# Rework of the SSD decay-matrix construction in a two-layer hybrid kernel: segment differences, exponential, masking, and where the step size is applied

A Trainium2 kernel in Tile, reviewed for correctness before it was run.

## The reference

~~~python
import math
import jax, jax.numpy as jnp
from jax import lax
import numpy as np
D_MODEL = 1024
BATCH = 1
SEQ = 256
DEPTH = 2
ATT_HEAD_DIM = 64
ATT_HEADS = D_MODEL // ATT_HEAD_DIM
ATT_WIDTH = ATT_HEADS * ATT_HEAD_DIM
ROT_DIM = ATT_HEAD_DIM // 4
ROPE_THETA = 500000.0
MOBA_BLOCK = 256
MOBA_TOPK = 3
MOBA_Q_CHUNK = 16
SSM_EXPAND = 2
D_INNER = SSM_EXPAND * D_MODEL
SSM_HEAD_DIM = 64
SSM_HEADS = D_INNER // SSM_HEAD_DIM
SSM_GROUPS = 8
SSM_STATE = 128
SSM_CONV = 4
SSM_CHUNK = 256
XBC_DIM = D_INNER + 2 * SSM_GROUPS * SSM_STATE
D_FF = 4 * D_MODEL
ALPHA = (2 * DEPTH) ** 0.25
BETA = (8 * DEPTH) ** -0.25
LN_EPS = 1e-5
RMS_EPS = 1e-5
IN_SPLITS = (ATT_WIDTH, ATT_WIDTH, ATT_WIDTH, D_INNER, XBC_DIM, SSM_HEADS, D_MODEL, D_MODEL)
IN_WIDTH = sum(IN_SPLITS)
kernel_name = 'moba_ssd_gated_hybrid_deepnorm'
def _split(a, sizes):
    offsets = [int(o) for o in np.cumsum(sizes)[:-1]]
    return jnp.split(a, offsets, axis=-1)
def _pad_seq(t, s_pad):
    widths = [(0, 0)] * t.ndim
    widths[1] = (0, s_pad - t.shape[1])
    return jnp.pad(t, widths)
def layer_norm(x, g, b):
    xf = x.astype(jnp.float32)
    mu = xf.mean(-1, keepdims=True)
    var = jnp.square(xf - mu).mean(-1, keepdims=True)
    return ((xf - mu) * lax.rsqrt(var + LN_EPS) * g.astype(jnp.float32) + b.astype(jnp.float32)).astype(x.dtype)
def partial_rope(t, positions):
    half = ROT_DIM // 2
    inv_freq = ROPE_THETA ** (-jnp.arange(0, ROT_DIM, 2, dtype=jnp.float32) / ROT_DIM)
    ang = positions.astype(jnp.float32)[..., None] * inv_freq
    cos = jnp.cos(ang)[:, :, None, :]
    sin = jnp.sin(ang)[:, :, None, :]
    tf = t.astype(jnp.float32)
    x1, x2 = tf[..., :half], tf[..., half:ROT_DIM]
    out = jnp.concatenate([x1 * cos - x2 * sin, x2 * cos + x1 * sin, tf[..., ROT_DIM:]], axis=-1)
    return out.astype(t.dtype)
def moba_attention(q, k, v):
    bsz, nh, s, hd = q.shape
    nblk = -(-s // MOBA_BLOCK)
    s_pad = nblk * MOBA_BLOCK
    pad = ((0, 0), (0, 0), (0, s_pad - s), (0, 0))
    q, k, v = jnp.pad(q, pad), jnp.pad(k, pad), jnp.pad(v, pad)
    kb = k.reshape(bsz, nh, nblk, MOBA_BLOCK, hd)
    vb = v.reshape(bsz, nh, nblk, MOBA_BLOCK, hd)
    k_mean = kb.astype(jnp.float32).mean(axis=3)
    gate = jnp.einsum('bhsd,bhnd->bhsn', q.astype(jnp.float32), k_mean)
    q_blk = jnp.arange(s_pad) // MOBA_BLOCK
    past = jnp.arange(nblk)[None, :] < q_blk[:, None]
    gate = jnp.where(past, gate, -jnp.inf)
    topk = min(MOBA_TOPK, nblk)
    _, sel = lax.top_k(gate, topk)
    nq = s_pad // MOBA_Q_CHUNK
    q_c = jnp.moveaxis(q.reshape(bsz, nh, nq, MOBA_Q_CHUNK, hd), 2, 0)
    sel_c = jnp.moveaxis(sel.reshape(bsz, nh, nq, MOBA_Q_CHUNK, topk), 2, 0)
    bi = jnp.arange(bsz)[:, None, None, None]
    hi = jnp.arange(nh)[None, :, None, None]
    scale = hd ** -0.5
    n_sel = topk * MOBA_BLOCK
    def attend(args):
        ci, qc, selc = args
        qpos = ci * MOBA_Q_CHUNK + jnp.arange(MOBA_Q_CHUNK)
        own = (ci * MOBA_Q_CHUNK) // MOBA_BLOCK
        k_sel = kb[bi, hi, selc]
        v_sel = vb[bi, hi, selc]
        k_own = lax.dynamic_index_in_dim(kb, own, axis=2, keepdims=False)
        v_own = lax.dynamic_index_in_dim(vb, own, axis=2, keepdims=False)
        s_sel = jnp.einsum('bhqd,bhqtkd->bhqtk', qc, k_sel).reshape(bsz, nh, MOBA_Q_CHUNK, n_sel)
        s_own = jnp.einsum('bhqd,bhkd->bhqk', qc, k_own)
        valid_sel = jnp.arange(topk)[None, :] < (qpos // MOBA_BLOCK)[:, None]
        valid_sel = jnp.repeat(valid_sel, MOBA_BLOCK, axis=1)
        valid_own = (own * MOBA_BLOCK + jnp.arange(MOBA_BLOCK))[None, :] <= qpos[:, None]
        valid = jnp.concatenate([valid_sel, valid_own], axis=1)
        scores = jnp.concatenate([s_sel, s_own], axis=-1).astype(jnp.float32) * scale
        probs = jax.nn.softmax(jnp.where(valid, scores, -jnp.inf), axis=-1)
        p_sel = probs[..., :n_sel].reshape(bsz, nh, MOBA_Q_CHUNK, topk, MOBA_BLOCK).astype(v.dtype)
        p_own = probs[..., n_sel:].astype(v.dtype)
        return (jnp.einsum('bhqtk,bhqtkd->bhqd', p_sel, v_sel)
                + jnp.einsum('bhqk,bhkd->bhqd', p_own, v_own))
    out = lax.map(attend, (jnp.arange(nq), q_c, sel_c))
    out = jnp.moveaxis(out, 0, 2).reshape(bsz, nh, s_pad, hd)
    return out[:, :, :s]
def causal_dwconv(u, w, bias):
    kw = w.shape[0]
    out = lax.conv_general_dilated(
        u, w[:, None, :].astype(u.dtype), window_strides=(1,), padding=[(kw - 1, 0)],
        dimension_numbers=('NWC', 'WIO', 'NWC'), feature_group_count=u.shape[-1])
    return out + bias.astype(u.dtype)
def ssd_chunked(xs, dt, a, bm, cm):
    f32 = jnp.float32
    bsz, l, h, p = xs.shape
    g, n = bm.shape[2], bm.shape[3]
    hg = h // g
    q = SSM_CHUNK
    nc = l // q
    xdt = (xs.astype(f32) * dt[..., None]).reshape(bsz, nc, q, g, hg, p)
    a_dt = (dt * a).reshape(bsz, nc, q, g, hg).transpose(0, 1, 3, 4, 2)
    a_cs = jnp.cumsum(a_dt, axis=-1)
    bc = bm.astype(f32).reshape(bsz, nc, q, g, n)
    cc = cm.astype(f32).reshape(bsz, nc, q, g, n)
    causal = jnp.tril(jnp.ones((q, q), dtype=bool))
    seg = a_cs[..., :, None] - a_cs[..., None, :]
    decay = jnp.where(causal, jnp.exp(jnp.where(causal, seg, 0.0)), 0.0)
    cb = jnp.einsum('bclgn,bcsgn->bcgls', cc, bc)
    y_diag = jnp.einsum('bcgkls,bcsgkp->bclgkp', cb[:, :, :, None] * decay, xdt)
    decay_states = jnp.exp(a_cs[..., -1:] - a_cs)
    xw = xdt * decay_states.transpose(0, 1, 4, 2, 3)[..., None]
    states = jnp.einsum('bcsgn,bcsgkp->bcgkpn', bc, xw)
    chunk_decay = jnp.exp(a_cs[..., -1])
    def step(carry, inp):
        st, dec = inp
        return carry * dec[..., None, None] + st, carry
    init = jnp.zeros((bsz, g, hg, p, n), f32)
    _, prev = lax.scan(step, init, (jnp.moveaxis(states, 1, 0), jnp.moveaxis(chunk_decay, 1, 0)))
    prev = jnp.moveaxis(prev, 0, 1)
    y_off = (jnp.einsum('bclgn,bcgkpn->bclgkp', cc, prev)
             * jnp.exp(a_cs).transpose(0, 1, 4, 2, 3)[..., None])
    return (y_diag + y_off).reshape(bsz, l, h, p)
def gated_rmsnorm(y, z, w):
    hf = y.astype(jnp.float32) * jax.nn.silu(z.astype(jnp.float32))
    hgp = hf.reshape(*hf.shape[:-1], SSM_GROUPS, D_INNER // SSM_GROUPS)
    hgp = hgp * lax.rsqrt(jnp.mean(jnp.square(hgp), axis=-1, keepdims=True) + RMS_EPS)
    return hgp.reshape(hf.shape) * w.astype(jnp.float32)
def mamba2_branch(z, xbc, dt_raw, conv_w, conv_b, dt_bias, a_log, d_skip, ssm_norm_w):
    bsz, s, _ = xbc.shape
    xbc = jax.nn.silu(causal_dwconv(xbc, conv_w, conv_b))
    xs, bm, cm = _split(xbc, (D_INNER, SSM_GROUPS * SSM_STATE, SSM_GROUPS * SSM_STATE))
    dt = jax.nn.softplus(dt_raw.astype(jnp.float32) + dt_bias.astype(jnp.float32))
    a = -jnp.exp(a_log.astype(jnp.float32))
    s_pad = -(-s // SSM_CHUNK) * SSM_CHUNK
    xh = xs.reshape(bsz, s, SSM_HEADS, SSM_HEAD_DIM)
    y = ssd_chunked(_pad_seq(xh, s_pad), _pad_seq(dt, s_pad), a,
                    _pad_seq(bm.reshape(bsz, s, SSM_GROUPS, SSM_STATE), s_pad),
                    _pad_seq(cm.reshape(bsz, s, SSM_GROUPS, SSM_STATE), s_pad))[:, :s]
    y = y + xh.astype(jnp.float32) * d_skip.astype(jnp.float32)[:, None]
    return gated_rmsnorm(y.reshape(bsz, s, D_INNER), z, ssm_norm_w).astype(xbc.dtype)
def hybrid_mixer(x, positions, w_in, conv_w, conv_b, dt_bias, a_log, d_skip, ssm_norm_w,
                 w_attn_proj, w_ssm_proj, w_out):
    bsz, s, _ = x.shape
    q, k, v, z, xbc, dt_raw, g_att, g_ssm = _split(x @ w_in, IN_SPLITS)
    heads = (bsz, s, ATT_HEADS, ATT_HEAD_DIM)
    q = partial_rope(q.reshape(heads), positions).transpose(0, 2, 1, 3)
    k = partial_rope(k.reshape(heads), positions).transpose(0, 2, 1, 3)
    v = v.reshape(heads).transpose(0, 2, 1, 3)
    att = moba_attention(q, k, v).transpose(0, 2, 1, 3).reshape(bsz, s, ATT_WIDTH)
    y_ssm = mamba2_branch(z, xbc, dt_raw, conv_w, conv_b, dt_bias, a_log, d_skip, ssm_norm_w)
    merged = (jax.nn.sigmoid(g_att) * (att @ w_attn_proj)
              + jax.nn.sigmoid(g_ssm) * (y_ssm @ w_ssm_proj))
    return merged @ w_out
def squared_relu_mlp(h, w_up, w_down):
    return jnp.square(jax.nn.relu(h @ w_up)) @ w_down
def setup_inputs(seed: int = 0) -> dict:
    key = jax.random.key(seed)
    ks = jax.random.split(key, 20)
    f32 = jnp.float32
    def nrm(k, shape, scale):
        return jax.random.normal(k, shape, f32) * scale
    x = jax.random.normal(ks[0], (BATCH, SEQ, D_MODEL), f32)
    start = jax.random.randint(ks[1], (BATCH, 1), 0, 1024)
    positions = (start + jnp.arange(SEQ)[None, :]).astype(jnp.int32)
    ln1_g = 1.0 + nrm(ks[2], (DEPTH, D_MODEL), 0.02)
    ln1_b = nrm(ks[3], (DEPTH, D_MODEL), 0.02)
    w_in = nrm(ks[4], (DEPTH, D_MODEL, IN_WIDTH), D_MODEL ** -0.5)
    conv_w = nrm(ks[5], (DEPTH, SSM_CONV, XBC_DIM), SSM_CONV ** -0.5)
    conv_b = nrm(ks[6], (DEPTH, XBC_DIM), 0.01)
    u = jax.random.uniform(ks[7], (DEPTH, SSM_HEADS), f32)
    dt0 = jnp.exp(u * (math.log(0.1) - math.log(0.001)) + math.log(0.001))
    dt_bias = dt0 + jnp.log(-jnp.expm1(-dt0))
    a_log = jnp.log(jax.random.uniform(ks[8], (DEPTH, SSM_HEADS), f32, 1.0, 16.0))
    d_skip = 1.0 + nrm(ks[9], (DEPTH, SSM_HEADS), 0.1)
    ssm_norm_w = 1.0 + nrm(ks[10], (DEPTH, D_INNER), 0.02)
    w_attn_proj = nrm(ks[11], (DEPTH, ATT_WIDTH, D_MODEL), BETA * ATT_WIDTH ** -0.5)
    w_ssm_proj = nrm(ks[12], (DEPTH, D_INNER, D_MODEL), BETA * D_INNER ** -0.5)
    w_out = nrm(ks[13], (DEPTH, D_MODEL, D_MODEL), BETA * D_MODEL ** -0.5)
    ln2_g = 1.0 + nrm(ks[14], (DEPTH, D_MODEL), 0.02)
    ln2_b = nrm(ks[15], (DEPTH, D_MODEL), 0.02)
    w_up = nrm(ks[16], (DEPTH, D_MODEL, D_FF), D_MODEL ** -0.5)
    w_down = nrm(ks[17], (DEPTH, D_FF, D_MODEL), BETA * D_FF ** -0.5)
    return {'x': x, 'positions': positions, 'ln1_g': ln1_g, 'ln1_b': ln1_b, 'w_in': w_in,
            'conv_w': conv_w, 'conv_b': conv_b, 'dt_bias': dt_bias, 'a_log': a_log,
            'd_skip': d_skip, 'ssm_norm_w': ssm_norm_w, 'w_attn_proj': w_attn_proj,
            'w_ssm_proj': w_ssm_proj, 'w_out': w_out, 'ln2_g': ln2_g, 'ln2_b': ln2_b,
            'w_up': w_up, 'w_down': w_down}
def reference(x, positions, ln1_g, ln1_b, w_in, conv_w, conv_b, dt_bias, a_log, d_skip,
              ssm_norm_w, w_attn_proj, w_ssm_proj, w_out, ln2_g, ln2_b, w_up, w_down):
    for i in range(DEPTH):
        mix = hybrid_mixer(x, positions, w_in[i], conv_w[i], conv_b[i], dt_bias[i], a_log[i],
                           d_skip[i], ssm_norm_w[i], w_attn_proj[i], w_ssm_proj[i], w_out[i])
        x = layer_norm(ALPHA * x + mix, ln1_g[i], ln1_b[i])
        x = layer_norm(ALPHA * x + squared_relu_mlp(x, w_up[i], w_down[i]), ln2_g[i], ln2_b[i])
    return x
_drawn_inputs = setup_inputs
def setup_inputs(seed=0):
    import zlib
    import numpy as np
    out = dict(_drawn_inputs(seed))
    spreads = {}
    factors = {'conv_b': 8.0, 'd_skip': 5.714, 'ssm_norm_w': 22.735, 'w_attn_proj': 3.102}
    for name, (base, spread) in spreads.items():
        noise = np.random.default_rng([zlib.crc32(name.encode()), seed]).standard_normal(out[name].shape)
        drawn = base * np.exp(spread * noise) if base else spread * noise
        out[name] = __import__('jax').numpy.asarray(drawn.astype(out[name].dtype))
    for name, factor in factors.items():
        out[name] = (out[name] * factor).astype(out[name].dtype)
    return out
~~~

## The kernel before

This version passed the check below.

Parts that the change does not touch are left out, as marked.

~~~python
import math
from collections import defaultdict
from contextlib import ExitStack
import numpy as np
import concourse.bass as bass
import concourse.tile as tile
from concourse import mybir
from concourse._compat import with_exitstack
F32 = mybir.dt.float32
F32R = mybir.dt.float32r
I32 = mybir.dt.int32
AF = mybir.ActivationFunctionType
OP = mybir.AluOpType
D = 1024
S = 256
DEPTH = 2
ALPHA = float(np.float32((2 * DEPTH) ** 0.25))
EPS = 1e-5
NEG = -1.0e30
KD = D // 128
CHUNK = 512
NP = 32 * 5 + 16 + 16
HALVES = 185
HALF = 1024
KF = 32
SLOTS = 370
LATE = 79
U_BUFS = 31
Y_BUFS = 4
LOAD_AHEAD = 8
LOW_AHEAD = 4
START = -10
SS0, SS_STRIDE = 72, 6.75
SS_AT = tuple(int(SS0 + SS_STRIDE * (2 * g + 1)) + 6 for g in range(8))
AT_S = (98, 111, 118, 125, 132, 138, 145, 152)
AT_V = (111, 125, 132, 138, 145, 152, 159, 165)
# ... lines 37 to 51 left out
def trunk(ctx: ExitStack, tc: tile.TileContext, x, xT, pos, w, pch, hp, lnp, out):
    nc = tc.nc
    PSUM = bass.MemoryType.PSUM
    consts = ctx.enter_context(tc.tile_pool(name="consts", bufs=1))
    sb = ctx.enter_context(tc.tile_pool(name="sb", bufs=1))
    ps = ctx.enter_context(tc.tile_pool(name="ps", bufs=1, space=PSUM))
    dram = ctx.enter_context(tc.tile_pool(name="dram", bufs=1, space=bass.MemoryType.DRAM))
# ... lines 59 to 64 left out
    W = {}
# ... lines 66 to 74 left out
    def u_tile(name, dt=F32, shape=(128, 2, CHUNK)):
        return sb.tile(list(shape), dt, name=name, tag="u", bufs=U_BUFS)
    def new_acc(name):
        return ps.tile([128, CHUNK], F32, name=name, tag="acc", bufs=4)
    def new_yav(name):
        return ps.tile([128, CHUNK], F32, name=name, tag="yav", bufs=2)
    def new_tmp(name):
        return ps.tile([128, CHUNK], F32, name=name, tag="tmp", bufs=2)
    raws = {}
    def pieces(key):
        return (slice(0, 512), slice(512, HALF)) if key == (0, 0) else (slice(0, HALF),)
    def load_half(key):
        L, h = key
# ... lines 88 to 90 left out
    def high_half(key):
        L, h = key
        hi = u_tile(f"whi{L}_{h}", F32R, (128, HALF))
        for c in pieces(key):
            nc.scalar.copy(out=hi[:, c], in_=raws[key][:, c])
        W[key] = hi
    def low_half(key):
# ... lines 98 to 100 left out
        for c in pieces(key):
            nc.vector.tensor_tensor(out=lo[:, c], in0=raw[:, c], in1=W[key][:, c].bitcast(F32), op=OP.subtract)
        W[key] = (W[key], lo)
    def need(L, h, s, early=None):
        low = s - LOW_AHEAD if early is None else early
        lows[low].append((L, h))
        highs[low - 2].append((L, h))
        loads[low - 2 - LOAD_AHEAD].append((L, h))
    def mm3(o, xh, xl, wh, wl, first, last):
        nc.tensor.matmul(o, xh, wh, start=first, stop=False)
        nc.tensor.matmul(o, xh, wl, start=False, stop=False)
        nc.tensor.matmul(o, xl, wh, start=False, stop=last)
    def cols(base, L, h0, src, alloc, nk=KD, outer_from=None, quiet=False):
        g = {}
        outer_from = nk if outer_from is None else outer_from
        def one(t, k):
            if "o" not in g:
# ... lines 118 to 132 left out
        for t in range(2):
            for k in range(outer_from, nk, 2):
                if t == 0:
                    need(L, h0 + k // 2, s, base - 12 + k if quiet else None)
                slots[s] = (slot, [(t, k), (t, k + 1)])
                s += 1
# ... lines 139 to 169 left out
    ident = consts.tile([128, 128], F32, name="ident")
# ... lines 171 to 173 left out
    cmask = consts.tile([128, 384], F32, name="cmask")
    amask = consts.tile([128, 384], F32, name="amask")
    mhalf = consts.tile([128, 8], F32, name="mhalf")
    ones = consts.tile([128, 128], F32R, name="ones")
    def late_consts():
# ... lines 179 to 185 left out
        nc.gpsimd.memset(mhalf, -0.5)
        nc.vector.tensor_scalar(out=ones, in0=ident, scalar1=0.0, scalar2=1.0, op0=OP.mult, op1=OP.add)
    x_tok = consts.tile([128, 2, D], F32, name="x_tok")
    def new_x(name):
        return (sb.tile([128, KD, S], F32R, name=name + "h", tag="xh", bufs=1),
                sb.tile([128, KD, S], F32R, name=name + "l", tag="xl", bufs=1))
    X = {}
# ... lines 193 to 198 left out
    def split_x(j, a=0, b=2):
        k = slice(2 * j + a, 2 * j + b)
        hi = X[0][0][:, k, :]
        nc.scalar.copy(out=hi, in_=xraw[j][:, a:b])
        nc.vector.tensor_tensor(out=X[0][1][:, k, :], in0=xraw[j][:, a:b], in1=hi.bitcast(F32), op=OP.subtract)
    def load_x_tok():
        nc.gpsimd.dma_start(out=x_tok, in_=x.rearrange("(t p) d -> p t d", p=128))
    cos2 = consts.tile([128, 2, 16], F32, name="cos2")
    sin2 = consts.tile([128, 2, 16], F32, name="sin2")
    R = {}
    def rope_load():
        R["posi"] = consts.tile([128, 2], I32, name="posi")
        nc.gpsimd.dma_start(out=R["posi"], in_=pos)
        R["invf"] = consts.tile([128, 8], F32, name="invf")
        for j in range(8):
            nc.gpsimd.memset(R["invf"][:, j:j + 1], float(np.float32(500000.0 ** (-2.0 * j / 16.0))))
        for n in ("ang", "nrev"):
            R[n] = consts.tile([128, 2, 8], F32, name=n)
    def rope_angles():
        posf = consts.tile([128, 2], F32, name="posf")
        ang, nrev, MAGIC = R["ang"], R["nrev"], 12582912.0
        nc.vector.tensor_copy(posf, R["posi"])
        for t in range(2):
            nc.vector.tensor_scalar(out=ang[:, t, :], in0=R["invf"], scalar1=posf[:, t:t + 1], scalar2=None,
                                    op0=OP.mult)
        nc.vector.tensor_scalar(out=nrev, in0=ang, scalar1=1.0 / (2.0 * math.pi), scalar2=MAGIC,
                                op0=OP.mult, op1=OP.add)
        nc.vector.tensor_scalar(out=nrev, in0=nrev, scalar1=MAGIC, scalar2=None, op0=OP.subtract)
    def rope_reduce(a, b):
        ang, nrev = R["ang"], R["nrev"]
        for p in _two_pi_pieces(8, 6)[a:b]:
            nc.vector.scalar_tensor_tensor(out=ang, in0=nrev, scalar=-p, in1=ang, op0=OP.mult, op1=OP.add)
    def rope_sin():
        ang = R["ang"]
        nc.vector.tensor_scalar(out=ang, in0=ang, scalar1=3.1415925, scalar2=-3.1415925, op0=OP.min, op1=OP.max)
        nc.scalar.activation(sin2[:, :, 8:16], ang, AF.Sin)
    def rope_cos():
        ang, nrev = R["ang"], R["nrev"]
        nc.vector.tensor_scalar(out=sin2[:, :, 0:8], in0=sin2[:, :, 8:16], scalar1=-1.0, scalar2=None, op0=OP.mult)
        nc.vector.scalar_tensor_tensor(out=nrev, in0=ang, scalar=-1.0, in1=ang, op0=OP.mult, op1=OP.min)
        nc.vector.tensor_scalar(out=nrev, in0=nrev, scalar1=math.pi / 2, scalar2=None, op0=OP.add)
        for h in range(2):
            nc.scalar.activation(cos2[:, :, 8 * h:8 * h + 8], nrev, AF.Sin)
    def split_psum(s, hi, lo, src):
        nc.scalar.copy(out=hi, in_=src)
        if s is None:
            nc.vector.tensor_tensor(out=lo, in0=src, in1=hi.bitcast(F32), op=OP.subtract)
            return
        at(s, lambda: nc.vector.tensor_tensor(out=lo, in0=src, in1=hi.bitcast(F32), op=OP.subtract))
    def new_T(name):
        return (u_tile(name + "h", F32R, (128, 4, S)), u_tile(name + "l", F32R, (128, 4, S)))
    def transpose_half(s, dst, src, t, j, name):
        tp = new_tmp(name).rearrange("p (k s) -> p k s", k=4)
        for k in range(4):
            nc.tensor.transpose(tp[:, k, :], src[:, k * 128:k * 128 + 128], ident)
        split_psum(s, dst[0][:, j:j + 4, t * 128:t * 128 + 128], dst[1][:, j:j + 4, t * 128:t * 128 + 128], tp)
    def transpose_pair(src, c, name):
        tp = new_tmp(name).rearrange("p (k s) -> p k s", k=2)
        for k in range(2):
            for t in range(2):
                nc.tensor.transpose(tp[:, k, t * 128:t * 128 + 128],
                                    src[:, t, c + k * 128:c + k * 128 + 128], ident)
        return tp
    def rstd_of(dst, src, n):
        nc.gpsimd.tensor_tensor(out=dst, in0=src, in1=mhalf[:, 0:n], op=OP.pow)
    class Norm:
# ... lines 265 to 267 left out
        def part(self, t, n, bn=True):
            if n == 0:
                self.st[t] = sb.tile([128, 2, 6], F32, name=f"{self.name}st{t}", tag="st", bufs=3)
                self.mv[t] = sb.tile([128, 4], F32, name=f"{self.name}mv{t}", tag="mv", bufs=3)
            xs = x_tok[:, t, n * CHUNK:n * CHUNK + CHUNK]
            nc.vector.scalar_tensor_tensor(out=xs, in0=xs, scalar=ALPHA, in1=self.mix(n, t),
                                           op0=OP.mult, op1=OP.add)
            if bn:
                self.bn(t, n)
        def bn(self, t, n):
            nc.vector.bn_stats(out=self.st[t][:, n, :], in_=x_tok[:, t, n * CHUNK:n * CHUNK + CHUNK])
        def stats(self, t):
            mv = self.mv[t]
            nc.vector.bn_aggr(out=mv[:, 0:2], in_=self.st[t])
            nc.vector.tensor_scalar(out=mv[:, 2:3], in0=mv[:, 1:2], scalar1=EPS, scalar2=None, op0=OP.add)
            rstd_of(mv[:, 3:4], mv[:, 2:3], 1)
        def scale(self, t, ns=(0, 1)):
            mv, gb = self.mv[t], self.gb()
            for n in ns:
                xs = x_tok[:, t, n * CHUNK:n * CHUNK + CHUNK]
                nc.vector.scalar_tensor_tensor(out=xs, in0=xs, scalar=mv[:, 0:1], in1=gb[n][:, 0, :],
                                               op0=OP.subtract, op1=OP.mult)
                nc.vector.scalar_tensor_tensor(out=xs, in0=xs, scalar=mv[:, 3:4], in1=gb[n][:, 1, :],
                                               op0=OP.mult, op1=OP.add)
                if self.final:
                    eng = nc.sync if n == 0 else nc.scalar
                    eng.dma_start(out=out[t * 128:t * 128 + 128, n * CHUNK:n * CHUNK + CHUNK], in_=xs)
        def turn(self, t, n):
            transpose_half(None, X[self.xn], x_tok[:, t, n * CHUNK:n * CHUNK + CHUNK], t, 4 * n,
                           f"{self.name}x{t}{n}")
    def load_ln(dst, L, which):
# ... lines 299 to 304 left out
    def plan_layer(L):
        B = L * SLOTS
        P = {}
        def load_params():
            P["pc"] = sb.tile([128, NP], F32, name=f"pc{L}", tag="pc", bufs=2)
            nc.gpsimd.dma_start(out=P["pc"], in_=pch[L])
            P["hp"] = sb.tile([128, 2, 32], F32, name=f"hpt{L}", tag="hpt", bufs=2)
# ... lines 312 to 315 left out
        xsrc = lambda k: (X[2 * L][0], X[2 * L][1], k)
        def gemm_ct(o, h, half, src=None, k0=None, nh=1):
            wh, wl = W[L, h]
            src = src or xsrc
            k0 = 4 * half if k0 is None else k0
            for i in range(4):
                k, c = k0 + i, (4 * half + i) * 128
# ... lines 323 to 331 left out
        def dt_evac():
            P["dtc"] = sb.tile([32, S], F32, name=f"dtc{L}", tag="csT", bufs=2)
            nc.scalar.copy(out=P["dtc"], in_=P["dtp"][0:32, 0:S])
        def dt_tok():
            dtp = new_tmp(f"dtt{L}")
# ... lines 337 to 340 left out
        def dt_softplus():
            hpt, dtp = P["hp"], P["dtp"]
            aneg = sb.tile([128, 32], F32, name=f"aneg{L}", tag="aneg", bufs=1)
            dt = sb.tile([128, 2, 32], F32, name=f"dt{L}", tag="dt", bufs=2)
            dw = sb.tile([128, 4, 64], F32, name=f"dw{L}", tag="dw", bufs=1)
            P["dt"] = dt
            dt2 = dt.rearrange("p t h -> p (t h)")
            nc.vector.tensor_tensor(out=dt, in0=dtp[:, 0:64].rearrange("p (t h) -> p t h", t=2),
                                    in1=hpt[:, 0, :].unsqueeze(1).to_broadcast([128, 2, 32]), op=OP.add)
            nc.vector.scalar_tensor_tensor(out=dw[:, 0, :], in0=dt2, scalar=-1.0, in1=dt2, op0=OP.mult, op1=OP.min)
            nc.scalar.activation(aneg, hpt[:, 1, :], AF.Exp)
            nc.scalar.activation(dw[:, 0, :], dw[:, 0, :], AF.Exp)
            nc.vector.tensor_scalar(out=aneg, in0=aneg, scalar1=-1.0, scalar2=None, op0=OP.mult)
            nc.vector.tensor_scalar(out=dw[:, 1, :], in0=dw[:, 0, :], scalar1=2.0, scalar2=None, op0=OP.add)
            nc.vector.reciprocal(out=dw[:, 1, :], in_=dw[:, 1, :])
            nc.vector.tensor_tensor(out=dw[:, 1, :], in0=dw[:, 0, :], in1=dw[:, 1, :], op=OP.mult)
            nc.vector.tensor_tensor(out=dw[:, 2, :], in0=dw[:, 1, :], in1=dw[:, 1, :], op=OP.mult)
            nc.vector.tensor_scalar(out=dw[:, 3, :], in0=dw[:, 2, :], scalar1=2.0 / 15.0, scalar2=None, op0=OP.mult)
            for j in (13, 11, 9, 7, 5, 3):
                nc.vector.scalar_tensor_tensor(out=dw[:, 3, :], in0=dw[:, 3, :], scalar=2.0 / j, in1=dw[:, 2, :],
                                               op0=OP.add, op1=OP.mult)
            nc.vector.scalar_tensor_tensor(out=dw[:, 3, :], in0=dw[:, 3, :], scalar=2.0, in1=dw[:, 1, :],
                                           op0=OP.add, op1=OP.mult)
            nc.vector.scalar_tensor_tensor(out=dt2, in0=dt2, scalar=0.0, in1=dw[:, 3, :], op0=OP.max, op1=OP.add)
            adt = sb.tile([128, 2, 32], F32, name=f"adt{L}", tag="adt", bufs=1)
            P["adt"] = adt
            nc.vector.tensor_tensor(out=adt, in0=dt, in1=aneg.unsqueeze(1).to_broadcast([128, 2, 32]), op=OP.mult)
        def dt_sums():
            adt = P["adt"]
            csp = new_tmp(f"csp{L}")
            nc.tensor.matmul(csp[0:32, 0:256], adt[:, 0, :], cmask[:, 0:256], start=True, stop=False)
            nc.tensor.matmul(csp[0:32, 128:256], adt[:, 1, :], cmask[:, 0:128], start=False, stop=True)
            csT = sb.tile([32, S], F32, name=f"csT{L}", tag="csT", bufs=2)
            nc.scalar.copy(out=csT, in_=csp[0:32, 0:256])
            P["csT"] = csT
            P["csd"] = dram.tile([32, S], F32, name=f"csd{L}", tag="csd", bufs=2)
            nc.sync.dma_start(out=P["csd"], in_=csT)
        def dt_turn():
            ctp = new_tmp(f"ctp{L}")
            for t in range(2):
                nc.tensor.transpose(ctp[:, t * 32:t * 32 + 32], P["csT"][:, t * 128:t * 128 + 128],
                                    ident[0:32, 0:32])
            cst = sb.tile([128, 2, 32], F32, name=f"cst{L}", tag="cst", bufs=2)
            nc.vector.tensor_copy(cst.rearrange("p t h -> p (t h)"), ctp[:, 0:64])
            P["cst"] = cst
        need(L, 4, B + 8)
        for half in range(2):
            slots[B + 8 + half] = (dt_slot, half)
        at(B + 10, dt_evac)
        at(B + 12, dt_tok)
        at(B + 12, dt_softplus)
        at(B + 17, dt_sums)
        at(B + 27, dt_turn)
        busy.update(B + i for i in (12, 17, 27))
        XB = B + 10
        cacc, c4s = {}, {}
        def conv_slot(i, half):
            if half == 0:
                cacc[i] = new_acc(f"acc_x{L}_{i}")
            gemm_ct(cacc[i][:, 0:S], 5 + i, half)
        def conv_taps(i, first):
            if i % 4 == 0 and first:
                c4s[i // 4] = u_tile(f"cv{L}_{i // 4}", shape=(128, 4, S))
            pc, c, o = P["pc"], c4s[i // 4][:, i % 4, :], cacc[i][:, 0:S]
            q = i * 5
            if first:
                nc.scalar.activation(c, o, AF.Identity, scale=pc[:, q + 3:q + 4], bias=pc[:, q + 4:q + 5])
                return
            for j in range(3):
                d = 3 - j
                nc.vector.scalar_tensor_tensor(out=c[:, d:S], in0=o[:, 0:S - d], scalar=pc[:, q + j:q + j + 1],
                                               in1=c[:, d:S], op0=OP.mult, op1=OP.add)
        def conv_silu(b):
            nc.scalar.activation(c4s[b], c4s[b], AF.Silu)
        xs_t, cbm = {}, {}
        def xs_turn(b, t):
            if t == 0:
                xs_t[b] = u_tile(f"xs{L}{b}")
            tp = new_tmp(f"xtp{L}{b}{t}")
            for i in range(4):
                nc.tensor.transpose(tp[:, i * 128:i * 128 + 128], c4s[b][:, i, t * 128:t * 128 + 128], ident)
            nc.scalar.copy(out=xs_t[b][:, t, :], in_=tp)
        def cb_make(g):
            c4 = c4s[4 + g // 2]
            bt, ct = c4[:, 2 * (g % 2), :], c4[:, 2 * (g % 2) + 1, :]
            cp = new_tmp(f"cbp{L}{g}")
            nc.tensor.matmul(cp[:, 0:256], bt[:, 0:128], ct, start=True, stop=True)
            nc.tensor.matmul(cp[:, 256:384], bt[:, 128:256], ct[:, 128:256], start=True, stop=True)
            cbm[g] = sb.tile([128, 384], F32, name=f"cb{L}{g}", tag="cb", bufs=8)
            nc.vector.tensor_tensor(out=cbm[g], in0=cp[:, 0:384], in1=cmask, op=OP.mult)
        for i in range(32):
            need(L, 5 + i, XB + 2 * i)
            for half in range(2):
                slots[XB + 2 * i + half] = (conv_slot, i, half)
            at(XB + 2 * i + 2, conv_taps, i, True)
            at(XB + 2 * i + 3, conv_taps, i, False)
        for b in range(8):
            r = XB + 8 * b + 8
            at(r + 2, conv_silu, b)
            for j in range(2):
                if b < 4:
                    at(res(r + 7 + j), xs_turn, b, j)
                else:
                    at(res(r + 5 + j), cb_make, 2 * (b - 4) + j)
        T = {}
        def qk_evac(which, c, f):
            tk = T[which + "s", c] = u_tile(f"{which}s{L}{c}")
            for t in range(2):
                nc.scalar.copy(out=tk[:, t, :], in_=f.tile[t])
        def qk_rope(which, c):
            tk = T[which + "s", c]
            rt = sb.tile([128, 2, 8, 16], F32, name=f"{which}r{L}{c}", tag="rope", bufs=1)
            t4 = tk.rearrange("p t (h d) -> p t h d", h=8)
            for o in range(2):
                nc.vector.tensor_tensor(
                    out=rt[:, :, :, 8 * o:8 * o + 8], in0=t4[:, :, :, 8 - 8 * o:16 - 8 * o],
                    in1=sin2[:, :, 8 * o:8 * o + 8].unsqueeze(2).to_broadcast([128, 2, 8, 8]), op=OP.mult)
            a = t4[:, :, :, 0:16]
            nc.vector.tensor_tensor(out=a, in0=a, in1=cos2.unsqueeze(2).to_broadcast([128, 2, 8, 16]), op=OP.mult)
            nc.vector.tensor_tensor(out=a, in0=a, in1=rt, op=OP.add)
        def qk_turn(which, c, j):
            if j == 0:
                T[which, c] = u_tile(f"{which}T{L}{c}", shape=(128, 4, S))
            tp = transpose_pair(T[which + "s", c], 256 * j, f"{which}tp{L}{c}{j}")
            eng = nc.scalar.copy if j == 0 else nc.vector.tensor_copy
            eng(out=T[which, c][:, 2 * j:2 * j + 2, :], in_=tp)
        def v_evac(c, f):
            T["v", c] = u_tile(f"v{L}{c}")
            for t in range(2):
                nc.scalar.copy(out=T["v", c][:, t, :], in_=f.tile[t])
        for c in range(2):
            for i, which in enumerate("qkv"):
# ... lines 473 to 475 left out
                cols(base, L, 37 + 4 * (j - 1) if j else 0, xsrc, f,
                     outer_from=0 if (j == 0 and L) else None, quiet=True)
                if which == "v":
                    at(base + 8, v_evac, c, f)
# ... lines 480 to 504 left out
        for d, name, base, h0, n, func in ((zs, "z", B + 114, 57, 4, AF.Silu), (ga, "ga", B + 146, 73, 2, AF.Sigmoid),
                                           (gs, "gs", B + 162, 81, 2, AF.Sigmoid)):
            for b in range(n):
                banks = [ct_bank(base, h0, 4 * b + 2 * j, 4 * b + 2 * j + 2, name, None) for j in range(2)]
                at(base + 8 * b + 8, act_evac, d, b, banks, func, name)
        G = {}
# ... lines 511 to 520 left out
        def at_mask(h, sp):
            e = sb.tile([128, 384], F32, name=f"pe{L}_{h}", tag="e15", bufs=4)
            nm = sb.tile([128, 6], F32, name=f"nm{L}_{h}", tag="nm", bufs=3)
            for t, (a, b) in enumerate(((0, 128), (128, 384))):
                nc.vector.tensor_tensor_reduce(out=e[:, a:b], in0=sp[:, a:b], in1=amask[:, a:b], scale=-0.125,
                                               scalar=3.0e38, op0=OP.add, op1=OP.min, accum_out=nm[:, t:t + 1])
            G["e", h], G["nm", h] = e, nm
        def at_exp(h):
            e, nm = G["e", h], G["nm", h]
            for t, (a, b) in enumerate(((0, 128), (128, 384))):
                nc.scalar.activation(e[:, a:b], e[:, a:b], AF.Exp, scale=-1.0, bias=nm[:, t:t + 1],
                                     accum_out=nm[:, 2 + t:3 + t])
        def at_norm(h):
            e, nm = G["e", h], G.pop(("nm", h))
            nc.vector.reciprocal(out=nm[:, 4:6], in_=nm[:, 2:4])
            for t, (a, b) in enumerate(((0, 128), (128, 384))):
                nc.vector.tensor_scalar(out=e[:, a:b], in0=e[:, a:b], scalar1=nm[:, 4 + t:5 + t], scalar2=None,
                                        op0=OP.mult)
        def at_turn(h):
            e = G.pop(("e", h))
            tp = new_tmp(f"pt{L}_{h}")
            for i in range(3):
                nc.tensor.transpose(tp[:, i * 128:i * 128 + 128], e[:, i * 128:i * 128 + 128], ident)
            pt = sb.tile([128, 384], F32, name=f"pts{L}_{h}", tag="pt", bufs=2)
            nc.scalar.copy(out=pt, in_=tp[:, 0:384])
            G["pt", h] = pt
        def at_av(p):
            g = p // 2
            if p % 2 == 0:
                G["av", g] = new_yav(f"av{L}{g}").rearrange("p (k s) -> p k s", k=2)
            av = G["av", g][:, p % 2, :]
            for t, (a, b) in enumerate(((0, 256), (256, 384))):
                for i in range(2):
                    h = 2 * p + i
                    hs = slice((h % 8) * 64, (h % 8) * 64 + 64)
                    nc.tensor.matmul(av[64 * i:64 * i + 64, 128 * t:256], T["v", h // 8][:, t, hs],
                                     G["pt", h][:, a:b], start=(t == 0), stop=(t == 1))
            for i in range(2):
                G.pop(("pt", 2 * p + i))
        def at_out(s, g):
            if g % 2 == 0:
                attT[g // 2] = new_T(f"attT{L}{g // 2}")
            r = slice(2 * (g % 2), 2 * (g % 2) + 2)
            split_psum(s, attT[g // 2][0][:, r, :], attT[g // 2][1][:, r, :], G.pop(("av", g)))
        def at_pair(p):
            s = B + AT_S[p]
            at(s, at_scores, p)
            for i in range(2):
                at(s + 1 + i, at_exp, 2 * p + i)
                at(s + 2 + i, at_norm, 2 * p + i)
            v = B + AT_V[p]
            r = v - 5
            for i in range(2):
                r = res(r)
                at(r, at_turn, 2 * p + i)
                r += 1
            assert r < v
            at(v, at_av, p)
            if p % 2 == 1:
                at(v + 1, at_out, v + 1, p // 2)
        E = {}
        yT = {}
        def ss_load(p):
            E["pb", p] = sb.tile([128, 2, S], F32, name=f"pb{L}_{p}", tag="pb", bufs=2)
            nc.sync.dma_start(out=E["pb", p].rearrange("p i s -> p (i s)"),
                              in_=P["csd"][2 * p:2 * p + 2, :].rearrange("h s -> (h s)").partition_broadcast(128))
        def ss_seg(p):
            pb = E.pop(("pb", p))
            e = sb.tile([128, 2, 384], F32, name=f"ev{L}_{p}", tag="e3", bufs=3)
            cst = P["cst"]
            for i in range(2):
                h = 2 * p + i
                for t in range(2):
                    nc.vector.tensor_scalar(out=e[:, i, 256 * t:256 + 128 * t], in0=pb[:, i, 128 * t:256],
                                            scalar1=cst[:, t, h:h + 1], scalar2=0.0,
                                            op0=OP.subtract, op1=OP.min)
            E[p] = e
        def ss_exp(p):
            nc.scalar.activation(E[p], E[p], AF.Exp)
        def ss_mask(p):
            e, dt, cb = E[p], P["dt"], cbm[p // 2]
            for i in range(2):
                h = 2 * p + i
                for t in range(2):
                    r = slice(256 * t, 256 + 128 * t)
                    nc.vector.scalar_tensor_tensor(out=e[:, i, r], in0=e[:, i, r], scalar=dt[:, t, h:h + 1],
                                                   in1=cb[:, r], op0=OP.mult, op1=OP.mult)
        def ss_y(p):
            g = p // 2
            if p % 2 == 0:
                E["yp", g] = new_yav(f"yp{L}{g}").rearrange("p (k s) -> p k s", k=2)
            yp, e, xt = E["yp", g][:, p % 2, :], E.pop(p), xs_t[p // 4]
            for t in range(2):
                for i in range(2):
                    hs = slice((2 * (p % 4) + i) * 64, (2 * (p % 4) + i) * 64 + 64)
                    nc.tensor.matmul(yp[64 * i:64 * i + 64, 128 * t:256], xt[:, t, hs],
                                     e[:, i, 256 * t:256 + 128 * t], start=(t == 0), stop=(t == 1))
        def ss_sum(g):
            y = sb.tile([128, 2, S], F32, name=f"y{L}{g}", tag="y", bufs=Y_BUFS)
            yp = E.pop(("yp", g))
            for k in range(2):
                ct = 2 * g + k
                nc.vector.scalar_tensor_tensor(out=y[:, k, :], in0=c4s[ct // 4][:, ct % 4, :],
                                               scalar=P["pc"][:, 176 + ct:177 + ct], in1=yp[:, k, :],
                                               op0=OP.mult, op1=OP.add)
            E["y", g] = y
        def ss_gate(g):
            y = E["y", g]
            k = 2 * (g % 2)
            nc.vector.tensor_tensor(out=y, in0=y, in1=zs[g // 2][:, k:k + 2, :], op=OP.mult)
        def ss_square(g):
            E["sq", g] = sb.tile([128, 2, S], F32, name=f"sq{L}{g}", tag="sq", bufs=1)
            nc.scalar.activation(E["sq", g], E["y", g], AF.Square)
        def ss_add(g):
            sq = E["sq", g]
            nc.vector.tensor_tensor(out=sq[:, 0, :], in0=sq[:, 0, :], in1=sq[:, 1, :], op=OP.add)
        def ss_sq_high(g):
            E["sh", g] = sb.tile([128, 2, S], F32R, name=f"sh{L}{g}", tag="sh", bufs=1)
            nc.scalar.copy(out=E["sh", g][:, 0, :], in_=E["sq", g][:, 0, :])
        def ss_sq_low(g):
            sh = E["sh", g]
            nc.vector.tensor_tensor(out=sh[:, 1, :], in0=E.pop(("sq", g))[:, 0, :], in1=sh[:, 0, :].bitcast(F32),
                                    op=OP.subtract)
        def ss_mean(g):
            tp = new_tmp(f"sqp{L}{g}")
            sh = E.pop(("sh", g))
            for j in range(2):
                nc.tensor.matmul(tp[:, 0:S], ones, sh[:, j, :], start=(j == 0), stop=(j == 1))
            r = sb.tile([128, S], F32, name=f"rs{L}{g}", tag="rs", bufs=1)
            rc = sb.tile([128, 8], F32, name=f"rc{L}{g}", tag="rc", bufs=2)
            nc.vector.transpose(r, tp[:, 0:S])
            nc.vector.tensor_scalar(out=rc, in0=r.rearrange("p (b r) -> p b r", b=8)[:, :, 0],
                                    scalar1=1.0 / 256.0, scalar2=EPS, op0=OP.mult, op1=OP.add)
            rstd_of(rc, rc, 8)
            E["rs", g], E["rc", g] = r, rc
        def ss_rstd(g):
            nc.vector.transpose(E["rs", g].rearrange("p (b r) -> p b r", b=8),
                                E.pop(("rc", g)).unsqueeze(2).to_broadcast([128, 8, 32]))
        def ss_scale(g):
            y, r = E["y", g], E.pop(("rs", g))
            for k in range(2):
                ct = 2 * g + k
                nc.vector.scalar_tensor_tensor(out=y[:, k, :], in0=y[:, k, :],
                                               scalar=P["pc"][:, 160 + ct:161 + ct], in1=r,
                                               op0=OP.mult, op1=OP.mult)
        def ss_high(g):
            if g % 2 == 0:
                yT[g // 2] = new_T(f"yT{L}{g // 2}")
            k = 2 * (g % 2)
            nc.scalar.copy(out=yT[g // 2][0][:, k:k + 2, :], in_=E["y", g])
        def ss_low(g):
            k = 2 * (g % 2)
            hi, lo = (a[:, k:k + 2, :] for a in yT[g // 2])
            nc.vector.tensor_tensor(out=lo, in0=E.pop(("y", g)), in1=hi.bitcast(F32), op=OP.subtract)
        free = 0
        for g in range(8):
            v = B + SS_AT[g]
            for p in (2 * g, 2 * g + 1):
                s = int(B + SS0 + SS_STRIDE * p)
                at(s - 10, ss_load, p)
                at(s - 1, ss_seg, p)
                at(s + 2, ss_exp, p)
                at(s + 3, ss_mask, p)
                at(v, ss_y, p)
            at(v + 1, ss_sum, g)
            s = free = max(v + 2, B + 114 + 8 * (g // 2) + 10, free + 7)
            for i, step in ((-1, ss_gate), (1, ss_square), (2, ss_add), (3, ss_sq_high), (5, ss_sq_low)):
                at(s + i, step, g)
            s = res(s + 8)
            at(s, ss_mean, g)
            at(s + 2, ss_rstd, g)
            at(s + 2, ss_scale, g)
            at(s + 3, ss_high, g)
            at(s + 5, ss_low, g)
        for p in range(8):
            at_pair(p)
        mT, mb = {}, {}
        gb1, gb2 = [], []
        def ap_evac(c, g):
            a = ga[c // 4][:, c % 4:c % 4 + 2, :].rearrange("p k s -> p (k s)")
            nc.vector.tensor_tensor(out=a, in0=g["o"], in1=a, op=OP.mult)
        for c in range(0, 8, 2):
            g = ct_bank(B + 178, 89, c, c + 2, "ap", lambda k: (*attT[k // 4], k % 4))
            at(B + 178 + 2 * c + 5, ap_evac, c, g)
        def merge(c, g):
            m = gs[c // 4][:, c % 4, :]
            nc.vector.tensor_tensor(out=m, in0=g["o"][:, 0:S], in1=m, op=OP.mult)
            nc.vector.tensor_tensor(out=m, in0=m, in1=ga[c // 4][:, c % 4, :], op=OP.add)
        def merge_high(c):
            if c % 4 == 0:
                mT[c // 4] = new_T(f"mT{L}{c // 4}")
            nc.scalar.copy(out=mT[c // 4][0][:, c % 4, :], in_=gs[c // 4][:, c % 4, :])
        def merge_low(c):
            hi, lo = (a[:, c % 4, :] for a in mT[c // 4])
            nc.vector.tensor_tensor(out=lo, in0=gs[c // 4][:, c % 4, :], in1=hi.bitcast(F32), op=OP.subtract)
        for c in range(8):
            g = ct_bank(B + 194, 97, c, c + 1, "sp", lambda k: (*yT[k // 4], k % 4), nh=2)
            r = B + 194 + 4 * c + 4
            at(r, merge, c, g)
            at(r + (c < 7), merge_high, c)
            at(r + (c < 7), merge_low, c)
        at(B + 202, load_ln, gb1, L, 0)
# ... lines 723 to 733 left out
        for t in range(2):
# ... lines 735 to 740 left out
            at(e, nm1.stats, t)
            at(e, nm1.scale, t)
            busy.update((e + 3, e + 4))
        M = B + 242
# ... lines 745 to 750 left out
        def up_square(c, t):
            r = hr[c][:, t, :]
            nc.vector.tensor_tensor(out=r, in0=r, in1=r, op=OP.mult)
        def up_turn(s, t):
            if t == 0:
# ... lines 756 to 769 left out
        def up_high(c, j):
            if j == 0:
                hT[c] = new_T(f"hT{L}{c}")
            nc.scalar.copy(out=hT[c][0][:, 2 * j:2 * j + 2, :], in_=hr[c][:, j, :].rearrange("p (k s) -> p k s", k=2))
        def up_low(c, j):
            nc.vector.tensor_tensor(out=hT[c][1][:, 2 * j:2 * j + 2, :],
                                    in0=hr[c][:, j, :].rearrange("p (k s) -> p k s", k=2),
                                    in1=hT[c][0][:, 2 * j:2 * j + 2, :].bitcast(F32), op=OP.subtract)
        for c in range(1, 8):
            base = M + 8 + 16 * (c - 1)
# ... lines 780 to 808 left out
        if last:
            at(e, nm2.scale, 0, (0,))
            at(e + 2, nm2.part, 1, 0)
            at(e + 3, nm2.scale, 0, (1,))
            at(e + 4, nm2.part, 1, 1)
            at(e + 4, nm2.stats, 1)
            at(e + 4, nm2.scale, 1)
            return
        at(e, nm2.scale, 0)
        at(e + 2, nm2.part, 1, 0, False)
        at(e + 3, nm2.turn, 0, 0)
# ... lines 820 to 822 left out
        at(e + 4, nm2.stats, 1)
        at(e + 4, nm2.scale, 1)
        at(e + 7, nm2.turn, 1, 0)
        at(e + 8, nm2.turn, 1, 1)
# ... lines 827 to 877 left out
def _layout(inputs):
    f = {k: np.asarray(v) for k, v in inputs.items()}
    halves, pch, hp, lnp = [], [], [], []
    X = 5120
# ... lines 882 to 884 left out
    for L in range(DEPTH):
# ... lines 886 to 903 left out
        halves.append(down[28:32])
        cw = np.concatenate([f["conv_w"][L], f["conv_b"][L][None]], axis=0).T
        cp = np.stack([cw[o:o + 128] for o in order], axis=1).reshape(128, 160)
        pch.append(np.concatenate([cp, f["ssm_norm_w"][L].reshape(16, 128).T,
# ... lines 908 to 920 left out
def kernel(**inputs):
# ... lines 922 to 925 left out
    for name, a in _layout(inputs).items():
        a = np.ascontiguousarray(a)
        arrays[f"in_{name}_dram"] = a
        args.append(nc.dram_tensor(f"in_{name}_dram", a.shape, mybir.dt.from_np(a.dtype), kind="ExternalInput").ap())
    args.append(nc.dram_tensor("out_0_dram", (S, D), F32, kind="ExternalOutput").ap())
# ... lines 931 to 935 left out
~~~

## The change

The change takes work off the Vector engine in the SSD branch. Segment differences are formed on the Scalar engine as an absolute value with a per-partition bias of the negated cumulative sum, and the exponential then uses a scale of minus one. The step size `dt` is folded into the token-major `xs` while that tile is evacuated from PSUM, so four fused Vector instructions per head pair become one broadcast multiply by the masked CB matrix. The segment step moves two schedule slots later to sit directly in front of its exponential.

~~~diff
--- before.py
+++ after.py
@@ -380,10 +380,11 @@
             for t in range(2):
                 nc.tensor.transpose(ctp[:, t * 32:t * 32 + 32], P["csT"][:, t * 128:t * 128 + 128],
                                     ident[0:32, 0:32])
             cst = sb.tile([128, 2, 32], F32, name=f"cst{L}", tag="cst", bufs=2)
-            nc.vector.tensor_copy(cst.rearrange("p t h -> p (t h)"), ctp[:, 0:64])
-            P["cst"] = cst
+            nc.vector.tensor_scalar(out=cst.rearrange("p t h -> p (t h)"), in0=ctp[:, 0:64], scalar1=-1.0,
+                                    scalar2=None, op0=OP.mult)
+            P["ncst"] = cst
         need(L, 4, B + 8)
         for half in range(2):
             slots[B + 8 + half] = (dt_slot, half)
         at(B + 10, dt_evac)
@@ -418,9 +419,12 @@
                 xs_t[b] = u_tile(f"xs{L}{b}")
             tp = new_tmp(f"xtp{L}{b}{t}")
             for i in range(4):
                 nc.tensor.transpose(tp[:, i * 128:i * 128 + 128], c4s[b][:, i, t * 128:t * 128 + 128], ident)
-            nc.scalar.copy(out=xs_t[b][:, t, :], in_=tp)
+            nc.vector.tensor_tensor(out=xs_t[b][:, t, :].rearrange("p (h d) -> p h d", h=8),
+                                    in0=tp.rearrange("p (h d) -> p h d", h=8),
+                                    in1=P["dt"][:, t, 8 * b:8 * b + 8].unsqueeze(2).to_broadcast([128, 8, 64]),
+                                    op=OP.mult)
         def cb_make(g):
             c4 = c4s[4 + g // 2]
             bt, ct = c4[:, 2 * (g % 2), :], c4[:, 2 * (g % 2) + 1, :]
             cp = new_tmp(f"cbp{L}{g}")
@@ -585,27 +589,18 @@
             nc.sync.dma_start(out=E["pb", p].rearrange("p i s -> p (i s)"),
                               in_=P["csd"][2 * p:2 * p + 2, :].rearrange("h s -> (h s)").partition_broadcast(128))
         def ss_seg(p):
             pb = E.pop(("pb", p))
-            e = sb.tile([128, 2, 384], F32, name=f"ev{L}_{p}", tag="e3", bufs=3)
-            cst = P["cst"]
+            e = E[p] = sb.tile([128, 2, 384], F32, name=f"ev{L}_{p}", tag="e3", bufs=3)
             for i in range(2):
-                h = 2 * p + i
                 for t in range(2):
-                    nc.vector.tensor_scalar(out=e[:, i, 256 * t:256 + 128 * t], in0=pb[:, i, 128 * t:256],
-                                            scalar1=cst[:, t, h:h + 1], scalar2=0.0,
-                                            op0=OP.subtract, op1=OP.min)
-            E[p] = e
+                    nc.scalar.activation(e[:, i, 256 * t:256 + 128 * t], pb[:, i, 128 * t:256], AF.Abs,
+                                         bias=P["ncst"][:, t, 2 * p + i:2 * p + i + 1])
         def ss_exp(p):
-            nc.scalar.activation(E[p], E[p], AF.Exp)
+            nc.scalar.activation(E[p], E[p], AF.Exp, scale=-1.0)
         def ss_mask(p):
-            e, dt, cb = E[p], P["dt"], cbm[p // 2]
-            for i in range(2):
-                h = 2 * p + i
-                for t in range(2):
-                    r = slice(256 * t, 256 + 128 * t)
-                    nc.vector.scalar_tensor_tensor(out=e[:, i, r], in0=e[:, i, r], scalar=dt[:, t, h:h + 1],
-                                                   in1=cb[:, r], op0=OP.mult, op1=OP.mult)
+            nc.vector.tensor_tensor(out=E[p], in0=E[p], in1=cbm[p // 2].unsqueeze(1).to_broadcast([128, 2, 384]),
+                                    op=OP.mult)
         def ss_y(p):
             g = p // 2
             if p % 2 == 0:
                 E["yp", g] = new_yav(f"yp{L}{g}").rearrange("p (k s) -> p k s", k=2)
@@ -677,10 +672,10 @@
             v = B + SS_AT[g]
             for p in (2 * g, 2 * g + 1):
                 s = int(B + SS0 + SS_STRIDE * p)
                 at(s - 10, ss_load, p)
-                at(s - 1, ss_seg, p)
-                at(s + 2, ss_exp, p)
+                at(s + 1, ss_seg, p)
+                at(s + 1, ss_exp, p)
                 at(s + 3, ss_mask, p)
                 at(v, ss_y, p)
             at(v + 1, ss_sum, g)
             s = free = max(v + 2, B + 114 + 8 * (g // 2) + 10, free + 7)
~~~

## The check

The check is the build for the chip, then a run in the instruction-level simulator with its race detector on. The run must end, and the outputs must be finite and agree with the reference within bounds. The ways it can end:

A. it passes
B. a data race: two accesses to the same memory (SBUF, PSUM or DRAM) that nothing orders, a PSUM bank conflict among them
C. a semaphore race: a wait that different increments can meet, or an increment or clear that is not ordered with a wait and can change what the wait sees
D. deadlock or hang: instructions wait on each other for ever, whether the build finds the cycle, the simulator stops, or the run times out
E. NaN or inf turns up in an output or on the way
F. wrong values: finite, but they differ from the reference by more than the check allows
G. a read of memory that was never written or still holds another tile's data, or an access out of bounds
H. the build refuses the kernel: no space, an operand or instruction that the hardware rules do not allow, or a check of the builder such as low-precision accumulation
I. the chip stops the program with an error

## The review, before the run

**Algebra of the decay.** The old code computed `min(pb - cst, 0)`, then `Exp`. The new code computes `Exp(-|pb + ncst|)`, with `ncst = -cst` from an exact multiply by -1.0.
- `dt` comes from a softplus and `aneg` is negative, so the cumulative sum does not rise. For l >= s the difference is <= 0, so -|d| = d.
- For l < s the old clamp gave exp(0) = 1 and the new form gives a value in (0, 1]. Both are multiplied by `cbm`, which already carries `cmask`, so those entries become zero.
- Nothing can overflow. Large magnitudes underflow to zero, as they did before on the causal side.
- Rounding could make a neighbouring difference slightly positive. Abs then differs from the clamp only by that rounding.

**Moving `dt`.** `ss_y` contracts over source tokens, with `xt[:, t, hs]` as the stationary operand and `e[:, i, 256 * t:...]` as the moving one. The old factor `dt[:, t, h]` was per source token and head, so it belongs equally to `xt`.
- `xs_t[b]` holds heads 8b to 8b+7. `ss_y` picks head `2 * (p % 4) + i` of block `p // 4`, which is h = 2p + i.
- The broadcast `P["dt"][:, t, 8 * b:8 * b + 8]` over 64 channels matches that layout.
- The skip term in `ss_sum` reads `c4s`, not `xs_t`, so it does not pick up `dt`. No other reader of `xs_t` is shown.

**Order of production.** `dt_softplus` is at B+12 and the first `xs_turn` is no earlier than B+25. `dt_turn` writes `ncst` at B+27 and the first `ss_seg` is at B+73. The first `cb_make` is near B+55 and the first `ss_mask` at B+75. `ss_seg` and `ss_exp` share slot s+1 and are registered in that order. Existing code relies on same-slot order too, for example `merge_high` and `merge_low`.

**`pb` slots (bufs=2).** This is the lifetime the reschedule lengthens. `pb(p)` now lives from s-10 to s+1. `ss_load(p+2)` runs at int(s0 + 13.5) - 10, at least s+3, so the old reader is always emitted first and two slots suffice. In layer 1, B = 370 is an integer and changes nothing.

**`e3` slots (bufs=3).** `e(p)` is now first written at s+1. For even p its last read is at s(p+1)+6, at most s+13. `e(p+3)` is first written at s+21 or later. For odd p the last read is at s+6. No slot cycle arises.

**Other tags.** `cst` and `dt` keep two buffers for two layers. `xs_t` has the same first-write position in the `u` sequence, only on another engine. In the changed steps, `xs_turn` and `dt_turn`, `tmp` banks are still evacuated in the step that fills them.

**Coverage of `e`.** Per head, columns 0:256 and 256:384 are written, all 384. `Exp`, the masked multiply and `ss_y` read only those.

**Hardware rules.** The `xs_turn` multiply has one PSUM input and one SBUF input; the Trainium skill's PSUM page allows a Vector instruction at most one tensor from PSUM. The output is fp32 SBUF, and all operands start at partition 0. The zero-stride broadcasts have the same form as existing ones on `hpt`, `sin2` and `rc`. The in-place multiply in `ss_mask` uses identical input and output patterns.

**Activation.** The bias is a [128, 1] slice, like `nm[:, t:t + 1]` in `at_exp`. The Trainium skill's ScalarE page gives func(scale * in + bias) and lists abs as a filler in every table set, so Abs beside Exp needs no extra set.

**Synchronisation.** The changed code has no hand-written semaphore. All new accesses are ordinary tile reads and writes, and the DRAM tile `csd` is used as before.

**Least trusted place.** The Abs pass in `ss_seg` is the weakest point: it uses an activation function not seen elsewhere in the shown code, and its correctness rests on the monotone cumulative sum. The sign argument above closes the second point. A hidden reader of the renamed `P["cst"]` is the other residue, but with one SSD chunk there is no state path that would need it.

Chances: A 93%, B 1%, C 0.5%, D 1%, E 0.5%, F 2%, G 0.5%, H 1.3%, I 0.2%.
Forecast: A

## The result

The version passed the check.

## An earlier try

An earlier version of this change produced NaN or inf:

~~~text
NonfiniteError: dt.float32@pb0_15_3407_set+256:[[512, 128], [1, 256]]_acted has 2071 nonfinite elements, 6.3201904296875%
~~~

From that version to this one:

~~~diff
--- before.py
+++ after.py
@@ -582,29 +582,30 @@
             at(v, at_av, p)
             if p % 2 == 1:
                 at(v + 1, at_out, v + 1, p // 2)
         E = {}
         yT = {}
         def ss_load(p):
             E["pb", p] = sb.tile([128, 2, S], F32, name=f"pb{L}_{p}", tag="pb", bufs=2)
             nc.sync.dma_start(out=E["pb", p].rearrange("p i s -> p (i s)"),
                               in_=P["csd"][2 * p:2 * p + 2, :].rearrange("h s -> (h s)").partition_broadcast(128))
-        def ss_exp(p):
+        def ss_seg(p):
             pb = E.pop(("pb", p))
             e = E[p] = sb.tile([128, 2, 384], F32, name=f"ev{L}_{p}", tag="e3", bufs=3)
             for i in range(2):
                 for t in range(2):
-                    nc.scalar.activation(e[:, i, 256 * t:256 + 128 * t], pb[:, i, 128 * t:256], AF.Exp,
+                    nc.scalar.activation(e[:, i, 256 * t:256 + 128 * t], pb[:, i, 128 * t:256], AF.Abs,
                                          bias=P["ncst"][:, t, 2 * p + i:2 * p + i + 1])
+        def ss_exp(p):
+            nc.scalar.activation(E[p], E[p], AF.Exp, scale=-1.0)
         def ss_mask(p):
-            nc.vector.scalar_tensor_tensor(out=E[p], in0=E[p], scalar=1.0,
-                                           in1=cbm[p // 2].unsqueeze(1).to_broadcast([128, 2, 384]),
-                                           op0=OP.min, op1=OP.mult)
+            nc.vector.tensor_tensor(out=E[p], in0=E[p], in1=cbm[p // 2].unsqueeze(1).to_broadcast([128, 2, 384]),
+                                    op=OP.mult)
         def ss_y(p):
             g = p // 2
             if p % 2 == 0:
                 E["yp", g] = new_yav(f"yp{L}{g}").rearrange("p (k s) -> p k s", k=2)
             yp, e, xt = E["yp", g][:, p % 2, :], E.pop(p), xs_t[p // 4]
             for t in range(2):
                 for i in range(2):
                     hs = slice((2 * (p % 4) + i) * 64, (2 * (p % 4) + i) * 64 + 64)
                     nc.tensor.matmul(yp[64 * i:64 * i + 64, 128 * t:256], xt[:, t, hs],
@@ -666,18 +667,19 @@
             k = 2 * (g % 2)
             hi, lo = (a[:, k:k + 2, :] for a in yT[g // 2])
             nc.vector.tensor_tensor(out=lo, in0=E.pop(("y", g)), in1=hi.bitcast(F32), op=OP.subtract)
         free = 0
         for g in range(8):
             v = B + SS_AT[g]
             for p in (2 * g, 2 * g + 1):
                 s = int(B + SS0 + SS_STRIDE * p)
                 at(s - 10, ss_load, p)
+                at(s + 1, ss_seg, p)
                 at(s + 1, ss_exp, p)
                 at(s + 3, ss_mask, p)
                 at(v, ss_y, p)
             at(v + 1, ss_sum, g)
             s = free = max(v + 2, B + 114 + 8 * (g // 2) + 10, free + 7)
             for i, step in ((-1, ss_gate), (1, ss_square), (2, ss_add), (3, ss_sq_high), (5, ss_sq_low)):
                 at(s + i, step, g)
             s = res(s + 8)
             at(s, ss_mean, g)
~~~

## Which parts matter

Each of these was run through the same check:

- the change without its part at lines 422 to 422 (from `nc.scalar.copy(out=xs_t[b][:, t, :], in_=tp)`) of the kernel before: gave wrong values ("output 0 (1, 256, 1024): relative error 1.174e+00 (under 2e-2 is asked for); farthest at (0, 231, 935): -1.8322312831878662 for 3.632249355316162")

## Why

The version rests on three things: an exponent that cannot be positive, a `dt` factor applied exactly once, and tile lifetimes that still fit their slots.

**The exponent.** The old code clamped before the exponential, with `op0=OP.subtract, op1=OP.min` against 0.0. The new code writes `AF.Abs` with bias `P["ncst"]`, then `nc.scalar.activation(E[p], E[p], AF.Exp, scale=-1.0)`. The argument of `Exp` is therefore never above zero, and every entry lies between 0 and 1.

On the causal side the cumulative sum does not rise, so `-|d|` equals `d`, rounding aside. On the other side the value differs from the old constant 1, but `cbm` is already multiplied by `cmask`, and a finite number times zero is zero. The definition of `cmask` is left out above. Its use as the cumulative-sum operand in `dt_sums` fits a triangular mask.

The earlier try decides that the bound must come before `Exp`. It ran `AF.Exp` directly on the biased difference and clamped afterwards with `op0=OP.min`. The tool reported `dt.float32@pb0_15_3407_set+256:[[512, 128], [1, 256]]_acted has 2071 nonfinite elements, 6.3201904296875%`.

The name fits layer 0, pair 15, with `i` = 1 and `t` = 0, which is head 31. The count is 2071 of 128 x 256 = 32768. The first 128 columns hold 128 x 127 / 2 = 8128 non-causal entries, so the count fits there, though the message gives no positions. By arithmetic, `min(inf, 1)` is 1, so the late clamp would have repaired the value. The check stops at the infinity itself.

**The step size.** `ss_mask` no longer multiplies by `dt`; `xs_turn` does, with `in1=P["dt"][:, t, 8 * b:8 * b + 8].unsqueeze(2).to_broadcast([128, 8, 64])`. `ss_y` contracts over source tokens, so the factor may sit on either operand. Block `b` holds heads 8b to 8b+7, and `ss_y` reads head 2p+i from block p // 4.

The run with the old `nc.scalar.copy(out=xs_t[b][:, t, :], in_=tp)` restored decides this. `dt` then multiplies neither matmul operand (it acts only through the decay), and the result was wrong values, "relative error 1.174e+00". The skip term in `ss_sum` reads `c4s`, which stays unscaled, as the reference needs.

**Order and slots.**
- `dt_softplus` at B+12 precedes the first `xs_turn`, at B+25 or later.
- `dt_turn` at B+27 writes `ncst` before the first `ss_seg` at B+73.
- `ss_seg` and `ss_exp` share slot s+1, and `ss_seg` is registered first.
- `pb` has two slots. Pair p+2 is loaded at s+3 or later, after pair p is read at s+1.
- `e3` has three slots. Pair p is last read by s+13, and pair p+3 is first written at s+21 or later.

**Small slips, not run.** Dropping `scale=-1.0` would give `exp(+|d|)`, which grows on both sides and can overflow as the earlier try did. Leaving `cst` unnegated would add the two sums instead of subtracting them. Keeping `dt` in `ss_mask` as well would apply it twice.

**Not settled.** The earlier try already had the read of `pb` at s+1, the negated `ncst` and the broadcast in `ss_mask`, and differs from this version in the exponential and the clamp; no run takes out any of those three alone. No run shows how much slack the slot counts have.

## On a chip

The pass does not show how close the chip's own `Abs` and `Exp` tables come to the simulator's values, nor whether the added activations cause extra table loads. The Trainium skill's "ScalarE: Activation LUTs" page puts abs in every shipped set and gives exp a 400 ULP budget, so neither is expected to matter; this rests on that page, not on a run.

## The review in hindsight

The forecast of A was right. Two steps decided it. The first was the sign argument ending in "Nothing can overflow", which is exactly the property the earlier try lacked. The second was tracing `dt` from `ss_mask` to `xs_t` with the head indices worked out, and noting that `ss_sum` reads `c4s`; the run without the new `xs_turn` multiply confirms that the factor is needed there.

The slot counts for `pb` and `e3` were done with real numbers and agree with the code.

One small flaw: the review says the non-causal values lie in (0, 1] and shortly after allows underflow to zero, so the range should include 0. It also states the zeroing by `cbm` without saying why finiteness matters there: infinity times zero would be NaN, so the mask needs a finite value in front of it, which the bounded exponent gives.

## What to carry to other kernels

When a clamp around an exponential is moved or replaced, check that the bound still acts on the argument; a `min` after the exponential came too late, because this check rejects an infinity on the way even when later arithmetic would hide it. Check also the entries that a mask will zero, since they are computed before the mask reaches them. When a factor moves from one matmul operand to the other, follow it along the contraction index, confirm that it appears exactly once, and confirm that other readers of the original data stay unscaled.
